# A change to a kernel

A Trainium2 kernel in raw Bass. Each change is traced through the code before it is run; then its result is given, and at the end why.

## The inputs

From the reference program:

~~~python
D_MODEL = 1024
BATCH = 1
SEQ = 256
DEPTH = 2
D_MIX = D_MODEL
SB_HEAD_DIM = 64
SB_HEADS = (D_MIX // 2) // SB_HEAD_DIM
SB_WIDTH = SB_HEADS * SB_HEAD_DIM
SB_BLOCK = 128
GLA_HEADS = 4
GLA_DV = (D_MIX // 2) // GLA_HEADS
GLA_DK = GLA_DV // 2
GLA_K_WIDTH = GLA_HEADS * GLA_DK
GLA_V_WIDTH = GLA_HEADS * GLA_DV
GLA_RANK = 16
GLA_GATE_NORM = 16.0
GLA_CHUNK = 64
D_IN_PROJ = 3 * SB_WIDTH + 2 * GLA_K_WIDTH + 2 * GLA_V_WIDTH + GLA_RANK
N_GROUPS = 4
EXPERTS_PER_GROUP = 8
TOP_K_IN_GROUP = 2
D_EXPERT = 256
N_MOD = 6
EPS = 1e-6
MIX_WIDTH = D_MODEL
LRU_WIDTH = MIX_WIDTH // 2
LRU_BLOCKS = 8
LRU_BLOCK_DIM = LRU_WIDTH // LRU_BLOCKS
CONV_WIDTH = 4
LRU_C = 8.0
N_HEADS = 8
HEAD_DIM = (MIX_WIDTH - LRU_WIDTH) // N_HEADS
N_KV = 2
Q_PER_KV = N_HEADS // N_KV
NSA_WIDTH = N_HEADS * HEAD_DIM
KV_WIDTH = N_KV * HEAD_DIM
N_BRANCHES = 3
CMP_BLOCK = 32
CMP_STRIDE = 16
SEL_BLOCK = 64
SEL_TOPN = 16
WINDOW = 512
Q_BLOCK = 128
FORCE_BONUS = 1e4
NEG = -1e30
PEER_HEADS = 8
def setup_inputs(seed=0):
    out = dict(first_inputs(seed))
    for name, value in second_inputs(seed + 1).items():
        if name != "x":
            out[name + "_2"] = value
    return out
def setup_inputs(seed=0):
    import zlib
    import numpy as np
    out = dict(_drawn_inputs(seed))
    spreads = {}
    factors = {'norm_mix': 2.733,
     'b_gk': 2.932,
     'q_gain': 8.0,
     'k_gain': 4.769,
     'gla_gain': 4.872,
     'b_router_grp': 11.707,
     'b_router_exp': 3.533,
     'lru_ba_2': 28.909,
     'lru_bx_2': 8.0,
     'cmp_pos_k_2': 30.392,
     'cmpk_b1_2': 48.414,
     'cmpk_b2_2': 64.0,
     'cmp_pos_v_2': 4.316,
     'cmpv_b1_2': 6.258,
     'cmpv_b2_2': 4.376,
     'gn_lru_g_2': 14.565,
     'gn_nsa_g_2': 15.355}
    for name, (base, spread) in spreads.items():
        noise = np.random.default_rng([zlib.crc32(name.encode()), seed]).standard_normal(out[name].shape)
        drawn = base * np.exp(spread * noise) if base else spread * noise
        out[name] = __import__('jax').numpy.asarray(drawn.astype(out[name].dtype))
    for name, factor in factors.items():
        out[name] = (out[name] * factor).astype(out[name].dtype)
    return out
~~~

## The kernel

This version passes the check below. Parts that the changes do not touch are left out, as marked.

~~~python
import itertools
import math
from contextlib import ExitStack
import numpy as np
import concourse.bass as bass
from concourse import mybir
F32 = mybir.dt.float32
U32 = mybir.dt.uint32
F32R = mybir.dt.float32r
ACT = mybir.ActivationFunctionType
ALU = mybir.AluOpType
AX = mybir.AxisListType
P = 128
D = 1024
KT = D // P
# ... lines 16 to 18 left out
NMOD = 6
# ... lines 20 to 44 left out
ADA_FIRST, ADA_REST = 2 * KT, (NMOD - 2) * KT
# ... lines 46 to 130 left out
def program(nc, a, out, plan=None, dumps=None):
    plan = plan or [("mix", 0), ("moe", 0), ("mix", 1), ("moe", 1), ("nsa", 0), ("peer", 0), ("nsa", 1), ("peer", 1)]
    ctx = ExitStack()
    with ctx:
        def sb(name, shape, dt=F32):
            return ctx.enter_context(nc.sbuf_tensor(name, shape, dt))
        S = {n: ctx.enter_context(nc.semaphore(n)) for n in SEMS}
# ... lines 138 to 163 left out
        PS = ctx.enter_context(nc.psum_tensor("PS", [P, 8, 512], F32))
# ... lines 165 to 302 left out
        def ada_step(n):
            part, n = divmod(n, ADA_FIRST + ADA_REST)
            if n < ADA_FIRST:
                return part, n % KT, n // KT
            return part, (n - ADA_FIRST) // 4, 2 + (n - ADA_FIRST) % 4
# ... lines 308 to 408 left out
        def _(pool):
            def ada(n0, n1):
                for n in range(n0, n1):
                    l, k, m = ada_step(n)
                    if n >= ADA_RING:
                        pool.wait_ge(S["ada_used"], n - ADA_RING + 1)
                    wk = a["w_ada"][l].rearrange("(k p) (m n) -> k m p n", p=P, n=D)
                    pool.dma_start(ADA_SLOT[n % ADA_RING], wk[k, m]).then_inc(ada_ready[n % ADA_RING], 16)
# ... lines 417 to 440 left out
            for kind, l in plan:
                s = SIDX[kind, l]
                if kind == "mix":
                    if s:
                        pool.wait_ge(S["x_ready"], s)
                    if l == 0:
                        ada(0, ADA_FIRST)
# ... lines 448 to 450 left out
                    if l == 0:
                        ada(ADA_FIRST, 2 * ADA_FIRST + ADA_REST)
                    else:
                        ada(2 * ADA_FIRST + ADA_REST, 2 * (ADA_FIRST + ADA_REST))
# ... lines 455 to 784 left out
                    act.wait_ge(S["slot_done"], n0 + e + 1)
                    if j >= 2:
                        act.wait_ge(S["ag_ok"], (8 + LATE) * l + 8 + j - 1)
                    A(pb[:, j % 2], PS[:, 4 + j, 0:T], ACT.Gelu_apprx_tanh).then_inc(S["gelu_ok"], 1)
                def first_hi(n):
                    act.wait_ge(S["ag_ok"], (8 + LATE) * l + 2 * n + 2)
                    split_hi(("peer", l), n)
                late_gelu(0)
                late_gelu(1)
                first_hi(0)
                late_gelu(2)
                first_hi(1)
                late_gelu(3)
                first_hi(2)
                first_hi(3)
                n0 = BASE_SPLIT["peer", l]
                for n in range(RING, EARLY):
                    split_hi(("peer", l), n)
                n0 += EARLY
                def step(i, first):
                    for j in range(PEER_STEP):
                        for c in range(2):
                            split_hi(("peer", l), EARLY + 2 * j + c, i, 2)
                        act.wait_ge(S["slot_done"], n0 + 1 if first and j == 0 else n0 + 2 * (PEER_STEP * i + j))
                        act.wait_ge(S["pw_ok"], PK * l + EARLY + PEER_STEP * i + j - 1)
                        A(pb[:, j % 2], PS[:, 4 + j, 0:T], ACT.Copy).then_inc(S["up_lo"], 1)
                        act.wait_ge(S["up_sum"], (PK - EARLY) * l + PEER_STEP * i + j + 1)
                        A(pb[:, j % 2], pb[:, j % 2], ACT.Gelu_apprx_tanh).then_inc(S["gelu_ok"], 1)
                step(0, True)
                with act.Fori(1, (PK - EARLY) // PEER_STEP) as i:
                    step(i, False)
                act.wait_ge(S["slot_done"], BASE_SPLIT["peer", l] + PEER_SLOTS)
                for q in range(2):
                    for t in range(TT):
                        last = A(L_["y"][:, t, 512 * q:512 * q + 512], PS[:, 2 * t + q, :], ACT.Copy)
                    last.then_inc(S["y2_ev"], 1)
                layer_norm(l, 1)
            act.wait_ge(S["col_load"], 48)
            A(csil[:], ccol[:], ACT.Silu).then_inc(S["csilu"], 1)
            fns = {"mix": mix, "moe": moe, "nsa": nsa, "peer": peer}
            for kind, l in plan:
                fns[kind](l)
        @block.vector
        def _(dve):
            V = nc.vector
            def ada(l, n0, n1):
                for n in range(l * (ADA_FIRST + ADA_REST) + n0, l * (ADA_FIRST + ADA_REST) + n1):
                    _, k, m = ada_step(n)
                    dve.wait_ge(ada_ready[n % ADA_RING], 16 * (n // ADA_RING + 1))
                    if k == 0:
                        V.tensor_scalar(ADA["acc"][:, m], ADA_SLOT[n % ADA_RING], csil[:, k:k + 1], None, ALU.mult).then_inc(S["ada_used"], 1)
                    else:
                        if m <= 2 or n == l * (ADA_FIRST + ADA_REST) + n0:
                            dve.drain()
                        V.scalar_tensor_tensor(ADA["acc"][:, m], ADA_SLOT[n % ADA_RING], csil[:, k:k + 1], ADA["acc"][:, m],
                                               ALU.mult, ALU.add).then_inc(S["ada_used"], 1)
                    if n - l * (ADA_FIRST + ADA_REST) + 1 in (KT, ADA_FIRST, ADA_FIRST + ADA_REST):
                        dve.drain().then_inc(S["ada_acc"], 1)
            def ada_mod(l, m0, m1, bank):
                mod, ga = mods[:, l], gas[:, l]
                dve.wait_ge(S["ada_ps"], 3 * l + min(m1, 3))
                V.tensor_tensor(mod[:, KT * m0:KT * m1], PS[:, bank, KT * m0:KT * m1], c1(l, "b_ada", KT * m0, KT * (m1 - m0)), ALU.add)
                dve.drain()
                for q, name in ((0, "norm_mix"), (1, "norm_ffn")):
                    if m0 <= 3 * q + 1 < m1:
                        V.scalar_tensor_tensor(ga[:, q], mod[:, 24 * q + 8:24 * q + 16], 1.0, c1(l, name), ALU.add, ALU.mult)
                dve.drain()
            def norm(s, rs):
                dve.wait_ge(S["norm_rs"], SIDX[s] + 1)
                for k in range(KT):
                    last = V.tensor_tensor(h[:, k], x[:, k], rs, ALU.mult)
                    if SIDX[s]:
                        last.then_inc(S["scaled"], 1)
            def split_lo(s, n, i=0, per=0):
                m = BASE_SPLIT[s] + n
                dve.wait_ge(S["hi_done"], SPLIT[s] + n + 1 + RING * per * i)
                V.tensor_tensor(w_lo[:, m % RING], ring[:, m % RING], w_hi[:, m % RING].bitcast(F32), ALU.subtract)\
                    .then_inc(S["lo_done"], 1)
            def mix(l):
                s, n0, p0 = ("mix", l), BASE["mix", l], PAIR["mix", l]
# ... lines 865 to 872 stand in the diff
                    norm(s, M["rs"])
                rest = iter(range(ADA_FIRST, ADA_FIRST + ADA_REST))
                def ada_part(n):
                    got = list(itertools.islice(rest, n))
                    ada(l, got[0], got[-1] + 1)
                ada_part(4)
                dve.wait_ge(S["gl_ln"], l + 1)
                b0, b1 = G["b0"], G["b1"]
                V.scalar_tensor_tensor(b1.rearrange("p (q c) t -> p q (c t)", q=2), G["gy"], 0.0,
                                       b0.rearrange("p (q c) t -> p q (c t)", q=2), ALU.min, ALU.subtract)
                dve.drain()
                V.tensor_scalar(b0, b1, 1.0 / 16.0, None, ALU.mult)
                d, src, dst = 1, b0, b1
                while d < CHUNK:
                    dve.drain()
                    V.tensor_tensor(dst[:, :, d:], src[:, :, d:], src[:, :, :CHUNK - d], ALU.add)
                    last = V.tensor_copy(dst[:, :, :d], src[:, :, :d])
                    src, dst, d = dst, src, 2 * d
                assert src is b0
                dve.drain()
                V.tensor_tensor(b1, b0[:, :, CHUNK - 1:CHUNK].to_broadcast([P, 8, CHUNK]), b0, ALU.subtract).then_inc(S["gl_b"], 1)
                V.memset(G["st"], 0.0)
                ada_part(14)
                dve.wait_ge(S["qk_rs"], l + 1)
                V.scalar_tensor_tensor(M["qkn"][:, 0:4], M["qk"][:, 0:4], c1(l, "q_gain"), M["rsq"][:, 0:4], ALU.mult, ALU.mult)
                V.scalar_tensor_tensor(M["qkn"][:, 4:8], M["qk"][:, 4:8], c1(l, "k_gain"), M["rsq"][:, 4:8],
                                       ALU.mult, ALU.mult).then_inc(S["qkn"], 1)
                dve.wait_ge(S["gl_e1"], l + 1)
                dve.wait_ge(S["pair_evac"], p0 + 6)
                ch = lambda v: v.rearrange("p (q c) t -> p q (c t)", q=2)
                V.scalar_tensor_tensor(G["qd"], M["gqk"][:, 0:2], GDK ** -0.5, ch(G["eb"]), ALU.mult, ALU.mult)
                V.tensor_tensor(G["ki"], M["gqk"][:, 2:4], ch(G["einv"]), ALU.mult)
                dve.wait_ge(S["gl_e2"], l + 1)
                V.tensor_tensor(G["ke"], M["gqk"][:, 2:4], ch(G["eend"]), ALU.mult).then_inc(S["gl_prod"], 1)
                ada_part(3)
                def masked(g):
                    z, b = M[f"z{g}"], 4 - 4 * g
                    dve.wait_ge(S["z_mm"], 2 * (2 * l + g) + 2)
                    for at, n, src in ((0, 256, PS[:, b:b + 2, :].rearrange("p a (b c) -> p (a b) c", c=256)),
                                       (1024, P, PS[:, b + 2, :].rearrange("p (b c) -> p b c", c=P))):
                        last = V.scalar_tensor_tensor(z[:, at:at + 4 * n].rearrange("p (b c) -> p b c", c=n), src, SBD ** -0.5,
                                                      M["sbmask"][:, at // 4:at // 4 + n].unsqueeze(1).to_broadcast([P, 4, n]), ALU.mult, ALU.add)
                    last.then_inc(S["zm_ok"], 1)
                def log_fail(g):
                    dve.wait_ge(S["ln_ok"], 2 * l + g + 1)
                    V.scalar_tensor_tensor(M[f"e{g}"], M[f"z{g}"], 0.0, M[f"e{g}"], ALU.max, ALU.add).then_inc(S["lf_ok"], 1)
                def argument(g):
                    b = 4 - 4 * g
                    dve.wait_ge(S["suf_mm"], 2 * l + g + 1)
                    V.tensor_tensor(M[f"z{g}"], PS[:, b:b + 3, :].rearrange("p a b -> p (a b)"), M[f"z{g}"], ALU.add).then_inc(S["arg_ok"], 1)
                dve.wait_ge(S["tab_load"], 16 * (TABS["mix", l] + 1))
                masked(0)
                ada_part(3)
                log_fail(0)
                masked(1)
                ada_part(2)
                argument(0)
                log_fail(1)
                ada_part(2)
                dve.wait_ge(S["sc_mm"], l + 1)
                V.tensor_tensor(G["sc"], PS[:, 4:6, :].rearrange("p a (b c) -> p (a b) c", c=P),
                                cc("glamask").unsqueeze(1).to_broadcast([P, 8, P]), ALU.mult).then_inc(S["sc_ok"], 1)
                argument(1)
                dve.wait_ge(S["kv_mm"], l + 1)
                st = G["st"]
                for c in range(NCH - 1):
                    for hh in range(GH):
                        o, q = GDK * (hh % 2), hh // 2
                        b, c0 = 6 - 2 * (c % 2), T * (c // 2)
                        kv = PS[o:o + GDK, b, c0 + P * q:c0 + P * q + P]
                        if c == 0:
                            last = V.tensor_copy(st[o:o + GDK, 0, hh], kv)
                        else:
                            last = V.scalar_tensor_tensor(st[o:o + GDK, c, hh], st[o:o + GDK, c - 1, hh],
                                                          G["eb"][o:o + GDK, 4 * q + c, CHUNK - 1:CHUNK], kv, ALU.mult, ALU.add)
                    if c < NCH - 2:
                        dve.drain()
                last.then_inc(S["states"], 1)
                ada_part(4)
                dve.wait_ge(S["o_rs"], l + 1)
# ... lines 953 to 958 left out
                for j in range(4):
# ... lines 960 to 965 left out
                    if l == 0:
                        ada(1, 5 * j, min(5 * j + 5, ADA_FIRST))
# ... lines 968 to 1390 left out
                    for j in range(PEER_STEP):
                        b = PEER_STEP * i + (EARLY + j)
                        for c in range(2):
                            split_lo(("peer", l), EARLY + 2 * j + c, i, 2)
                        f = pb[:, j % 2]
                        dve.wait_ge(S["up_lo"], (PK - EARLY) * l + PEER_STEP * i + j + 1)
                        V.tensor_tensor(f, f, PS[:, 4 + j, T:2 * T], ALU.add).then_inc(S["up_sum"], 1)
                        dve.wait_ge(S["gelu_ok"], PK * l + b + 1)
                        dve.wait_ge(S["slot_done"], n0 + j - 1 if first and j < 2 else n0 + 2 * (PEER_STEP * i + j) - 1)
                        g = GT[:, b] if isinstance(b, int) else GT[:, bass.ds(b, 1)].rearrange("p b t -> p (b t)")
                        V.tensor_tensor(f, f, g, ALU.mult)
                        dve.drain()
                        share(f, j)
                step(0, True)
                with dve.Fori(1, (PK - EARLY) // PEER_STEP) as i:
                    step(i, False)
                dve.wait_ge(S["slot_done"], BASE_SPLIT["peer", l] + PEER_SLOTS - 1)
                V.tensor_tensor(x[:], x_hi.bitcast(F32), x_lo.bitcast(F32), ALU.add)
                dve.drain()
                for j in range(4):
                    dve.wait_ge(S["y2t"], 4 * l + j + 1)
                    V.scalar_tensor_tensor(x[:, 2 * j:2 * j + 2], x[:, 2 * j:2 * j + 2], ALPHA,
                                           PS[:, 4 + j, :].rearrange("p (b c) -> p b c", c=T), ALU.mult, ALU.add).then_inc(S["z2_ok"], 1)
                dve.drain()
                layer_norm(l, 1)
            fns = {"mix": mix, "moe": moe, "nsa": nsa, "peer": peer}
            dve.wait_ge(S["cst_load"], 16)
            for kind, l in plan:
                fns[kind](l)
        @block.tensor
        def _(pe):
            mm = nc.tensor.matmul
            def mm3(dst, w, m, start, stop):
                mm(dst, w[0], m[0], start=start, stop=False)
                mm(dst, w[0], m[1], start=False, stop=False)
                return mm(dst, w[1], m[0], start=False, stop=stop)
            def filler(n, bank):
                for _ in range(n):
                    mm(PS[:, bank, 0:P], ident, ones, start=True, stop=True)
            def wait_split(s, m, i=0, per=0):
                pe.wait_ge(S["lo_done"], SPLIT[s] + m - BASE_SPLIT[s] + 1 + RING * per * i)
            def parts(m, c0, c1):
                return w_hi[:, m % RING, c0:c1], w_lo[:, m % RING, c0:c1]
            def ada_cols(l, m0, m1, bank):
                pe.wait_ge(S["ada_acc"], 3 * l + min(m1, 3))
                for j in range(KT * m0, KT * m1):
                    last = mm(PS[:, bank, j:j + 1], ADA["acc"][:, j // KT, P * (j % KT):P * (j % KT) + P], ones[:, 0:1], start=True, stop=True)
                last.then_inc(S["ada_ps"], 1)
            def squares(s, sq, j, bank=7):
                pe.wait_ge(S["norm_sq"], 4 * SIDX[s] + j + 1)
                for k in (2 * j, 2 * j + 1):
                    last = mm(PS[:, bank, 0:T], ones, sq[:, k], start=k == 0, stop=k == KT - 1)
                if j == 3:
                    last.then_inc(S["norm_ss"], 1)
            def pairs(n0, p0, n, rhs, ready=None):
                for j in range(n):
                    if p0 + j >= 4:
                        pe.wait_ge(S["pair_evac"], p0 + j - 3)
                    for q in range(2):
                        s = n0 + 2 * j + q
                        wait_slot(pe, s)
                        for k in range(KT):
                            if ready and j + q == 0:
                                wait_x(pe, ready, k)
                            last = mm(PS[:, (p0 + j) % 4, T * q:T * q + T], ring[:, s % RING, P * k:P * k + P], rhs[:, k],
                                      start=k == 0, stop=k == KT - 1)
                        last.then_inc(S["slot_done"], 1)
                    yield j
            def token_major(n0, i0, i1):
                for i in range(i0, i1):
                    s = n0 + i
                    wait_slot(pe, s)
                    for q in range(2):
                        for t in range(TT):
                            last = mm(PS[:, 3 + 4 * t, :], h[:, 2 * i + q, P * t:P * t + P], ring[:, s % RING, 512 * q:512 * q + 512],
                                      start=i + q == 0, stop=i == 3 and q == 1)
                    last.then_inc(S["slot_done"], 1)
            def mix(l):
                s, n0, p0 = ("mix", l), BASE["mix", l], PAIR["mix", l]
                for j in range(4):
# ... lines 1471 to 1476 stand in the diff
                    pe.wait_ge(S["chunk_ok"], KT * SIDX[s] + k + 1)
                    last = mm(PS[0:RANK, 4, 0:T], M["wglr"][:, k], h[:, k], start=k == 0, stop=k == KT - 1)
                last.then_inc(S["glr_mm"], 1)
                q_, k_, v_ = M["qkn"][:, 0:4], M["qkn"][:, 4:8], M["sbv"]
                def scores(g):
                    b = 4 - 4 * g
                    def near(par):
                        for i in (par, par + 2):
                            o, t = SBD * par, 2 * g + i // 2
                            last = mm(PS[:, b + par, T * (i // 2):T * (i // 2) + T], k_[o:o + SBD, t, 0:P], q_[o:o + SBD, t, :], start=True, stop=True)
                        return last
                    def far(par):
                        for i in (par, par + 2):
                            o, t = SBD * par, 2 * g + i // 2
                            last = mm(PS[:, b + 2, P * (2 * par + i // 2):P * (2 * par + i // 2) + P], k_[o:o + SBD, t, P:T], q_[o:o + SBD, t, P:T],
                                      start=True, stop=True)
                        return last
                    far(0).then_inc(S["z_mm"], 1)
                    near(1)
                    near(0)
                    pe.wait_ge(S["z_mm"], 2 * (2 * l + g) + 1)
                    far(1).then_inc(S["z_mm"], 1)
                def suffix(g):
                    b, lf = 4 - 4 * g, M[f"e{g}"]
                    pe.wait_ge(S["lf_ok"], 2 * l + g + 1)
                    for i in range(2):
                        mm(PS[:, b + i, :], cc("sufneg"), lf[:, 512 * i:512 * i + 512], start=True, stop=False)
                        mm(PS[:, b + i, :].rearrange("p (b c) -> p b c", c=256)[:, :, P:256], cc("negones"),
                           lf[:, 1024 + 256 * i:1024 + 256 * i + 256].rearrange("p (b c) -> p b c", c=P), start=False, stop=True)
                    mm(PS[:, b + 2, :], cc("sufneg"), lf[:, 1024:1536], start=True, stop=True).then_inc(S["suf_mm"], 1)
                def heads(g):
                    w = M[f"z{g}"]
                    pe.wait_ge(S["w_ok"], 2 * l + g + 1)
                    for i in range(4):
                        hh = 4 * g + 2 * (i % 2) + i // 2
                        o, c0 = SBD * (hh % 2), T * (i % 2)
                        mm(PS[o:o + SBD, 5 + g, c0:c0 + T], v_[:, 0, SBD * hh:SBD * hh + SBD], w[:, 256 * i:256 * i + 256], start=True, stop=False)
                        last = mm(PS[o:o + SBD, 5 + g, c0 + P:c0 + T], v_[:, 1, SBD * hh:SBD * hh + SBD], w[:, 1024 + P * i:1024 + P * i + P],
                                  start=False, stop=True)
                    last.then_inc(S["pv_mm"], 1)
                for j in pairs(n0, p0, 8, h):
                    if j == 0:
                        pe.wait_ge(S["glr_ev"], l + 1)
                        for q in range(2):
                            last = mm(PS[:, 5, T * q:T * q + T], M["gk2"][0:RANK, P * q:P * q + P], M["glr"][0:RANK, :], start=True, stop=True)
                        last.then_inc(S["gkz_mm"], 1)
                    if j == 4:
                        pe.wait_ge(S["gkz_ev"], 2 * (l + 1))
                        pe.wait_ge(S["qk_sq"], l + 1)
                        for i in range(4):
                            last = mm(PS[:, 4 + i, :], cc("headblk"), M["sq"][:, 2 * i:2 * i + 2], start=True, stop=True)
                        last.then_inc(S["qk_ss"], 1)
                    if j == 6:
                        pe.wait_ge(S["qkn"], l + 1)
                        scores(0)
                        pe.wait_ge(S["gl_prod"], l + 1)
                        for t in range(TT):
                            for q in range(2):
                                last = nc.tensor.transpose(PS[:, 7, P * (2 * t + q):P * (2 * t + q) + P], G["ke"][:, q, P * t:P * t + P], ident)
                        last.then_inc(S["kend_mm"], 1)
                pe.wait_ge(S["pair_evac"], p0 + 7)
                scores(1)
                suffix(0)
                pe.wait_ge(S["pair_evac"], p0 + 8)
                pe.wait_ge(S["kend_ev"], l + 1)
                token_major(n0 + 16, 0, 4)
                pe.wait_ge(S["arg_ok"], 2 * l + 1)
                for hh in range(GH):
                    o, q = GDK * (hh % 2), hh // 2
                    for t in range(TT):
                        r = 4 * (hh % 2) + hh // 2 * 2 + t
                        last = mm(PS[:, 4 + r // 4, P * (r % 4):P * (r % 4) + P], G["ki"][o:o + GDK, q, P * t:P * t + P],
                                  G["qd"][o:o + GDK, q, P * t:P * t + P], start=True, stop=True)
                last.then_inc(S["sc_mm"], 1)
                suffix(1)
                pe.wait_ge(S["gv_ev"], l + 1)
                pe.wait_ge(S["sc_ok"], l + 1)
                for c in range(NCH - 1):
                    r0, t = CHUNK * (c % 2), c // 2
                    b, c0 = 6 - 2 * (c % 2), T * (c // 2)
# ... lines 1557 to 1605 left out
            def moe(l):
# ... lines 1607 to 1609 left out
                filler(12, 4)
# ... lines 1611 to 1636 left out
                filler(6, 4)
# ... lines 1638 to 1662 left out
                filler(12, 7)
# ... lines 1664 to 1764 left out
            def nsa(l):
# ... lines 1766 to 1929 left out
                filler(9, 2)
            def peer(l):
# ... lines 1932 to 2027 left out
                if l + 1 < DEPTH:
                    filler(9, 2)
# ... lines 2030 to 2044 left out
    before = np.where(i < j, 0.0, NEG)
# ... lines 2046 to 2149 left out
~~~

## The check

Each version is built for the chip and then run in the instruction-level simulator with its race detector on. The run must end, and the outputs must be finite and agree with the reference within bounds. A version can fail by a data race, a semaphore race, a deadlock, NaN or inf, wrong values, a read of memory that it has not written, or a refusal by the build. The simulator fills memory that was never written with NaN and refuses most reads of bytes that still belong to an earlier tile.

## Change 1, to the kernel above

~~~diff
--- before.py
+++ after.py
@@ -865,8 +865,8 @@
                 if l == 0:
                     dve.wait_ge(S["csilu"], 1)
                     ada(0, 0, KT)
+                    ada(0, KT, ADA_FIRST)
                     norm(s, M["rs"])
-                    ada(0, KT, ADA_FIRST)
                     ada_mod(0, 0, 2, 6)
                     dve.drain().then_inc(S["scaled"], KT)
                 else:
@@ -1471,6 +1471,7 @@
                     squares(s, M["sq"], j)
                 if l == 0:
                     ada_cols(0, 0, 1, 6)
+                    filler(24, 3)
                     ada_cols(0, 1, 2, 6)
                 pe.wait_ge(S["aux1_load"], 32 * (l + 1))
                 for k in range(KT):
~~~

### Trace

1. Hunk one, vector queue, `mix(0)`: `ada(0, KT, ADA_FIRST)` moves from after `norm(s, M["rs"])` to before it. Touched: `ADA["acc"]`, `ADA_SLOT`, `csil`, semaphores `ada_ready`, `ada_used`, `ada_acc`; `norm` waits on `norm_rs` and writes `h`, reading `x` and `rs`. Hunk two, tensor queue, `mix(0)`: `filler(24, 3)` enters between `ada_cols(0, 0, 1, 6)` and `ada_cols(0, 1, 2, 6)`. It writes `PS[:, 3, 0:128]` from `ident` and `ones`; no semaphore.

2. Vector order, with KT=8 and ADA_FIRST=16. Before: n=0..7, norm, n=8..15, `ada_mod`. After: n=0..15, norm, `ada_mod`. `ada_step` gives n=0..7 m=0, k=0..7, and n=8..15 m=1, k=0..7. The increments of `ada_acc` fall at n+1=8 and 16, so its values are 1 and 2 as before.

3. Could the earlier ada wait on something that needs norm? Each n waits `ada_ready[n % ADA_RING] >= 16 * (n // ADA_RING + 1)`. The pool queue issues `ada(0, ADA_FIRST)` for l=0 in one loop, gated only by `ada_used >= n - ADA_RING + 1`. That count comes from earlier vector steps of the same loop. For s=0 the `x_ready` wait is skipped. Pool lines 448 to 450 follow the call, so they do not stand inside it. No cycle through this path.

4. Could `norm` starve? It waits `norm_rs >= 1`. That follows from `squares`, which waits `norm_sq` and increments `norm_ss` at j=3. The tensor queue runs squares first, then `ada_cols(0, 0, 1, 6)`, which waits `ada_acc >= 1`; that is supplied by n=7, before norm in either order. The producers of `norm_sq` and `norm_rs` are in left-out lines; for SIDX 0 the vector queue printed shows no producer between the two positions. The vector queue needs nothing from the tensor queue in `ada`.

5. Do `ADA["acc"]` or `ADA_SLOT` share bytes with `h`, `M["rs"]` or `M["sq"]`? The definitions are left out. In the earlier order, n=0..7 already wrote acc column 0 before norm, and the pool fills ring slots from the beginning regardless of norm. Of the vector queue's writes, only acc column 1 now newly comes before norm has read `rs`. If column 1 overlaid `sq`, the tensor squares might race; the layout line is not shown. Later, `ada_part` writes columns 2 to 5 while `M["qk"]`, `M["z0"]` and others are live, and column 1 stays live through `ada_cols` while h is being written, which speaks for separate storage from h. No printed line shows an overlap.

6. Drains: n=8 has k=0, a plain `tensor_scalar` into column 1; n=9 has m=1, so `m <= 2` gives `dve.drain()`. The drain at n=15 increments `ada_acc`. After it `norm` reads `x` and `rs`, written elsewhere and awaited. `ada_mod(0, 0, 2, 6)` waits `ada_ps >= 3*0 + min(0, 3)` = 0?

7. The argument named is m0, m1 = 0, 2, and the wait line reads `min(m1, 3)` with m1=2, so the threshold is 2; step 6 used m0 wrongly. Both `ada_cols` calls increment, so 2 is reached. `ada_mod` reads bank 6, columns 0 to 15, after it. `norm` writes `h`, and the drain with `scaled` plus KT comes after `ada_mod`, so readers of `scaled` still see h finished.

8. Filler: who else uses bank 3 at this moment? `pairs` uses bank `(p0 + j) % 4`; with plan position 0, this is later on the same tensor queue, and j=3 writes bank 3 with start=True. TensorE writes complete in program order per the Trainium skill's PSUM page. `token_major` uses banks 3 and 7, later still. Readers of bank 3 in `mix` wait on `slot_done` from the later pairs and `token_major`. `squares` uses bank 7, the ada columns bank 6, `glr` bank 4.

9. Could another engine touch bank 3 before? This is the kernel's first stage, l=0 in `mix`; no earlier stage has filled bank 3. The branch is `if l == 0`, so `mix(1)` never runs it.

10. Are the operands written? `squares` uses `ones` as weights before. `ident` is another constant; its load and the wait for it on the tensor queue are not printed. Is `ident` readable there? Vector waits `cst_load`, but the tensor queue's own wait stands, if at all, in left-out lines. `ada_cols` waits `ada_acc >= 1`, and that drain follows the vector's `dve.wait_ge(S["cst_load"], 16)`. So if `ident` comes with that load, the chain orders it before the filler, which follows `ada_cols(0, 0, 1, 6)`.

11. Legality: `ident` and `ones` feed `filler` in `moe` in the same form with 128 columns; the output is 512 bytes, inside one bank. Both are F32-like operands, start and stop true.

12. Weighing: the waits keep their values, no cycle appears, and bank 3 is idle. The riskiest new access is the filler's read of `ident`, closed by `cst_load` through `ada_acc`; the remaining doubt is the unseen layout of acc column 1. The forecast is a pass.

Verdict before the run: it passes the check (chance of passing: 86 in 100).

### Result

The version passed the check. It also gave the right result on a Trainium2 chip.

## Why change 1 passed

A near version failed with a data race:

~~~text
PsumBankConflict: PSUM bank conflict (core 0): PE WRITE(PS) and the earlier Activation READ(PS) both use PSUM bank 7, partitions 0-31, and nothing orders them: the earlier instruction is Activation instruction #6 and engine PE is only synchronized with Activation instructions through #5.
Prior Instruction I-3910 : ACT Activation wait:S[norm_ss]>=1 out=[dt.float32@arena_set+19072:[[46592, 128], [1, 256]]] in=[dt.float32@PS_set+3584:[[4096, 128], [1, 256]], 0.000001, 0.0009765625, 0] func=ActivationFunctionType.Ln 
[cut]
~~~

From that version to this one:

~~~diff
--- before.py
+++ after.py
@@ -1472,5 +1472,5 @@
                 if l == 0:
                     ada_cols(0, 0, 1, 6)
-                    filler(24, 7)
+                    filler(24, 3)
                     ada_cols(0, 1, 2, 6)
                 pe.wait_ge(S["aux1_load"], 32 * (l + 1))
~~~

`filler(24, 3)` is most exposed through the bank it scribbles on. It follows `squares` and `ada_cols(0, 0, 1, 6)` on the tensor queue, and its only recent wait there is `pe.wait_ge(S["ada_acc"], 3 * l + min(m1, 3))`, which concerns the vector engine.

The near version differs only in `filler(24, 7)`. Bank 7 holds the sum that `squares` leaves, and ScalarE reads it after `norm_ss>=1`: the message's read is at `PS_set+3584`, which is 7 × 512. The tensor queue does not wait for that read, so the message says PE is synchronized "only" through Activation `#5` while the reader is `#6`. The deciding rule, from the message and the Trainium skill's PSUM page, is that two engines on one bank and quadrant need an order between them.

With bank 3, the printed lines show no earlier user. The later `pairs` and `token_major` writers share the tensor queue, whose matmuls complete in program order. The lines that read bank 3 are partly left out.

The moved `ada(0, KT, ADA_FIRST)` needs no tensor result: it waits on `ada_ready`, fed by one pool loop gated by `ada_used`. `ada_acc` still reaches 1 and then 2, so both `ada_cols` calls proceed and `ada_mod` gets its 2 from `ada_ps`.

The trace in hindsight. Step 8 decided it, by listing who uses bank 3 and placing `squares` in bank 7, with step 9 ruling out an earlier stage. Step 6 is false: "`min(0, 3)` = 0?" should be `min(m1, 3)` with m1=2, so 2; step 7 corrects it.

Steps 5 and 10 rest on left-out lines (the placement of `ADA["acc"]` and the load of `ident`), as does step 8's claim that bank 3's readers wait on `slot_done`. The clean run settles the doubt about `ident` being unwritten and about an overlay of acc column 1 that the checker could see; the correct chip result agrees.

To carry over. When filler matmuls with no wait of their own are placed behind a reduction, check which PSUM bank another engine may still be reading, and pick a bank whose last reader is ordered before them.
